# A change to a kernel

A Trainium2 kernel in Tile for eight cores. Each change is traced through the code before it is run; then its result is given, and at the end why.

## The inputs

From the reference program:

~~~python
D_MODEL = 2048
BATCH = 1
SEQ = 256
DEPTH = 1
CHUNK = 64
EPS = 1e-6
NEG_INF = -1e30
GMLP_BLOCK = 128
GMLP_GROUPS = 8
GMLP_WIDTH = 1024
GMLP_GROUP_DIM = GMLP_WIDTH // GMLP_GROUPS
ATT_HEADS = 16
ATT_HEAD_DIM = 64
ATT_WIDTH = ATT_HEADS * ATT_HEAD_DIM
LEFT_CHUNKS = 8
BAND = LEFT_CHUNKS + 1
MAX_REL = 256
N_BRANCH = 2
IN_COLS = 2 * GMLP_WIDTH + 3 * ATT_WIDTH + N_BRANCH * D_MODEL
N_GROUPS = 4
EXPERTS_PER_GROUP = 8
TOP_K = 2
D_EXPERT = 512
N_MOD = 6
kernel_name = 'hybrid_gmlp_bandattn_hmoe_adaln'
_drawn_inputs = setup_float32
def setup_float32(seed: int = 0) -> dict:
    key = jax.random.key(0)
    ks = jax.random.split(key, 24)
    f32 = jnp.float32
    L, D = DEPTH, D_MODEL
    def nrm(k, shape, scale):
        return jax.random.normal(k, shape, f32) * scale
    return {
        'x': nrm(ks[0], (BATCH, SEQ, D), 1.0),
        'c': nrm(ks[1], (BATCH, D), 1.0),
        'ada_w': nrm(ks[2], (L, D, N_MOD * D), 0.5 * D ** -0.5),
        'ada_b': nrm(ks[3], (L, N_MOD * D), 0.02),
        'norm1_g': 1.0 + nrm(ks[4], (L, D), 0.1),
        'w_in': nrm(ks[5], (L, D, IN_COLS), D ** -0.5),
        'gmlp_ln_g': 1.0 + nrm(ks[6], (L, GMLP_WIDTH), 0.1),
        'gmlp_ln_b': nrm(ks[7], (L, GMLP_WIDTH), 0.02),
        'gmlp_w_s': nrm(ks[8], (L, GMLP_GROUPS, GMLP_BLOCK, GMLP_BLOCK), GMLP_BLOCK ** -0.5),
        'gmlp_b_s': 1.0 + nrm(ks[9], (L, GMLP_GROUPS, GMLP_BLOCK), 0.1),
        'rel_bias': nrm(ks[10], (L, ATT_HEADS, 2 * MAX_REL + 1), 0.5),
        'w_branch_a': nrm(ks[11], (L, GMLP_WIDTH, D), GMLP_WIDTH ** -0.5),
        'w_branch_b': nrm(ks[12], (L, ATT_WIDTH, D), ATT_WIDTH ** -0.5),
        'w_out': nrm(ks[13], (L, D, D), D ** -0.5),
        'norm2_g': 1.0 + nrm(ks[14], (L, D), 0.1),
        'w_group': nrm(ks[15], (L, D, N_GROUPS), D ** -0.5),
        'w_expert': nrm(ks[16], (L, N_GROUPS, D, EXPERTS_PER_GROUP), D ** -0.5),
        'w1': nrm(ks[17], (L, N_GROUPS, EXPERTS_PER_GROUP, D, D_EXPERT), D ** -0.5),
        'w3': nrm(ks[18], (L, N_GROUPS, EXPERTS_PER_GROUP, D, D_EXPERT), D ** -0.5),
        'w2': nrm(ks[19], (L, N_GROUPS, EXPERTS_PER_GROUP, D_EXPERT, D), D_EXPERT ** -0.5),
        'final_g': 1.0 + nrm(ks[20], (D,), 0.1),
    }
def setup_float32(seed=0):
    import zlib
    import numpy as np
    out = dict(_drawn_inputs(seed))
    spreads = {}
    factors = {'ada_b': 2.756,
     'gmlp_ln_g': 4.019,
     'gmlp_ln_b': 30.306,
     'gmlp_b_s': 4.245,
     'rel_bias': 3.328}
    for name, (base, spread) in spreads.items():
        noise = np.random.default_rng([zlib.crc32(name.encode()), seed]).standard_normal(out[name].shape)
        drawn = base * np.exp(spread * noise) if base else spread * noise
        out[name] = jnp.asarray(drawn.astype(out[name].dtype))
    for name, factor in factors.items():
        out[name] = (out[name] * factor).astype(out[name].dtype)
    return out
def setup_inputs():
    return {k: jnp.asarray(v).astype(jnp.bfloat16) for k, v in setup_float32(0).items()}
~~~

## The kernel

This version passes the check below.

~~~python
import contextlib
import concourse.bass as bass
from concourse import mybir
from concourse.masks import make_identity
G = [list(range(8))]
F32 = mybir.dt.float32
BF = mybir.dt.bfloat16
ALU = mybir.AluOpType
AF = mybir.ActivationFunctionType
AX = mybir.AxisListType
EPS = 1e-6
DEPTH = 3
BUFS = 25
CAP = 128
WIN = 80
NEG = -1e30
def input_shard_spec():
    ax = ("core_a", "core_b", "hbm")
    pair = ("core_a", "core_b")
    return {
        "c": (None, ax),
        "ada_w": (None, ax, None),
        "norm2_g": (None, ax),
        "gmlp_ln_g": (None, pair),
        "gmlp_ln_b": (None, pair),
        "gmlp_w_s": (None, pair, None, None),
        "gmlp_b_s": (None, pair, None),
        "rel_bias": (None, pair, None),
        "w_branch_a": (None, None, ax),
        "w_branch_b": (None, None, ax),
        "w_out": (None, None, ax),
        "w_group": (None, ax, None),
        "w_expert": (None, None, ax, None),
        "w1": (None, None, ax, None, None),
        "w3": (None, None, ax, None, None),
        "w2": (None, None, ax, None, None),
        "final_g": (ax,),
    }
class Stream:
    def __init__(self, tc, pool, bufs):
        self.tc, self.nc, self.pool, self.bufs = tc, tc.nc, pool, bufs
        self.srcs, self.tiles, self.used, self.gone, self.dmas = [], [], 0, set(), []
    def load(self, dst, src):
        d = self.nc.sync.dma_start(out=dst, in_=src)
        if len(self.dmas) >= DEPTH:
            self.tc.add_manual_dep(d.ins, self.dmas[-DEPTH].ins.name, mybir.DependencyInfo(mybir.DependencyClass.Sync, mybir.DependencyReason.DATA), reason="queue depth")
        self.dmas.append(d)
    def add(self, shape, src, cut=1):
        self.srcs.append((shape, src, cut))
        return len(self.srcs) - 1
    def pump(self):
        while len(self.tiles) < len(self.srcs) and len(self.tiles) < self.used + self.bufs:
            shape, src, cut = self.srcs[len(self.tiles)]
            t = self.pool.tile(shape, BF, name=f"w{len(self.tiles)}", tag="w")
            n = shape[1] // cut
            for i in range(cut):
                sl = slice(i * n, (i + 1) * n)
                self.load(t[:, sl], src[:, sl])
            self.tiles.append(t)
    def get(self, i):
        assert i < len(self.tiles), (i, len(self.tiles))
        return self.tiles[i]
    def done(self, i):
        self.gone.add(i)
        while self.used in self.gone:
            self.used += 1
        self.pump()
def kernel(tc, ins, outs):
    nc = tc.nc
    out = outs[0]
    pid = nc.sync.partition_id()
    pv = nc.vector.partition_id()
    V, A, P_, GP = nc.vector, nc.scalar, nc.tensor, nc.gpsimd
    ET = mybir.EngineType
    with contextlib.ExitStack() as st:
        wpool = st.enter_context(tc.tile_pool(name="w", bufs=BUFS))
        sb = st.enter_context(tc.tile_pool(name="sb", bufs=1))
        ps = st.enter_context(tc.tile_pool(name="ps", bufs=8, space=bass.MemoryType.PSUM))
        st.enter_context(tc.manual_schedule(engines={ET.SP, ET.PE, ET.DVE, ET.Activation}))
        def T(shape, dt=F32, name=None, bufs=1, tag=None):
            return sb.tile(shape, dt, name=name, tag=tag or name, bufs=bufs)
        def PS(shape, dt=F32, name="p"):
            return ps.tile(shape, dt, name=name, tag="ps")
        def xchg(dst, src, name, rearrange=None):
            with tc.collective(replica_groups=G, shared_outs=[dst], sems=1, stream=name) as cc:
                (recv,) = cc.sems
                kw = {"rearrange": "R p S f -> S p R f"} if rearrange else {"repeat": "R p f -> S p R f"}
                cc.remote_dma_broadcast_einops(dst, src, remote_sem=recv, **kw)
                cc.wait_inc(recv, 16, acquire=[dst])
        ws = Stream(tc, wpool, BUFS)
        x, ada, win = ins["x"], ins["ada_w"], ins["w_in"]
        xt = T([128, 2, 2048], BF, "xt", tag="b8", bufs=3)
        for tt in range(2):
            ws.load(xt[:, tt, :], x[0, tt * 128:(tt + 1) * 128, :])
        def adat(i):
            return ws.add([128, 2, 1024], ada[0, :, i * 1024:(i + 1) * 1024].rearrange("(k p) f -> p k f", p=128))
        odd = pid % 2
        def wcol(base, step):
            c = bass.ds((pid // 2) * 256 + base + odd * step, 256)
            return [ws.add([128, 8, 256], win[0, h * 1024:(h + 1) * 1024, c].rearrange("(k p) f -> p k f", p=128)) for h in range(2)]
        adaA = [adat(i) for i in range(4)]
        wv, wq, wk = wcol(1024, 3072), wcol(0, 2048), wcol(3072, 0)
        wgt = [ws.add([128, 8, 256], win[0, h * 1024:(h + 1) * 1024, bass.ds(pid * 256 + b, 256)].rearrange("(k p) f -> p k f", p=128))
               for b in (5120, 7168) for h in range(2)]
        wa = ws.add([128, 8, 256], ins["w_branch_a"][0].rearrange("(k p) f -> p k f", p=128))
        wb = ws.add([128, 8, 256], ins["w_branch_b"][0].rearrange("(k p) f -> p k f", p=128))
        wo = [ws.add([128, 8, 256], ins["w_out"][0, h * 1024:(h + 1) * 1024, :].rearrange("(k p) f -> p k f", p=128)) for h in range(2)]
        adaB = [adat(i) for i in range(4, 10)]
        adaC = [adat(i) for i in range(10, 12)]
        ew = []
        for g in range(4):
            w1t = [ws.add([128, 4, 512], ins["w1"][0, g, 0, h * 512:(h + 1) * 512, :].rearrange("(k p) f -> p k f", p=128)) for h in range(4)]
            w3t = [ws.add([128, 4, 512], ins["w3"][0, g, 0, h * 512:(h + 1) * 512, :].rearrange("(k p) f -> p k f", p=128)) for h in range(4)]
            w2t = [ws.add([128, 2048], ins["w2"][0, g, 0, h * 128:(h + 1) * 128, :]) for h in range(4)]
            ew.append((w1t, w3t, w2t))
        ws.pump()
        rows = T([116, 128], BF, "rows")
        crow = T([2, 128], BF, "crow")
        A.dma_start(out=crow[:], in_=ins["c"][0].rearrange("(n f) -> n f", f=128))
        A.dma_start(out=rows[0:96, :], in_=ins["ada_b"][0].rearrange("(n f) -> n f", f=128))
        A.dma_start(out=rows[96:112, :], in_=ins["norm1_g"][0].rearrange("(n f) -> n f", f=128))
        A.dma_start(out=rows[112:114, :], in_=ins["norm2_g"][0].rearrange("(n f) -> n f", f=128))
        idf = T([128, 128], F32, "idf")
        make_identity(nc, idf[:])
        mhalf = T([128, 2], F32, "mhalf")
        GP.memset(mhalf[:], -0.5)
        one1 = T([128, 1], F32, "one1")
        V.memset(one1[:], 1.0)
        wsrc = T([128, 512], BF, "wsrc")
        V.memset(wsrc[:], 0.0)
        onesb = T([128, 128], BF, "onesb")
        V.memset(onesb[:], 1.0)
        onesf = T([128, 128], F32, "onesf")
        V.memset(onesf[:], 1.0)
        idb = T([128, 128], BF, "idb")
        V.tensor_copy(idb[:], idf[:])
        dum = T([128, 1], F32, "dum")
        A.activation(dum[:], one1[:], AF.Gelu)
        def rsqrt(dst, src):
            GP.tensor_tensor(out=dst, in0=src, in1=mhalf[:], op=ALU.pow)
        def warm(n):
            p = PS([128, 512], F32, "warm")
            for _ in range(n):
                P_.matmul(p[:], lhsT=wsrc[:, 0:128], rhs=wsrc[:], start=True, stop=True)
        pcT = PS([128, 2], BF, "pcT")
        P_.transpose(pcT[:], crow[:], idb[0:2, 0:2])
        th = T([128, 2], F32, "th")
        A.activation(th[:], pcT[:], AF.Tanh, scale=0.5)
        ch = T([128, 2], F32, "ch")
        V.tensor_scalar(ch[:], pcT[:], 0.5, None, op0=ALU.mult)
        cs = T([128, 2], BF, "cs")
        V.scalar_tensor_tensor(cs[:], in0=th[:], scalar=1.0, in1=ch[:], op0=ALU.add, op1=ALU.mult)
        rp = PS([128, 116], BF, "rp")
        P_.transpose(rp[:], rows[:], idb[0:116, 0:116])
        vecs = T([128, 116], F32, "vecs")
        V.tensor_copy(vecs[:, 0:114], rp[:, 0:114])
        ab8 = T([128, 96], F32, "ab8")
        V.tensor_scalar(ab8[:], vecs[:, 0:96], 0.125, None, op0=ALU.mult)
        ss = T([128, 2], F32, "ss")
        scr = T([128, 2048], BF, "scr", tag="b4", bufs=4)
        scr1 = T([128, 2048], BF, "scr1", tag="b4", bufs=4)
        scr2 = T([128, 256], BF, "scr2")
        A.activation(scr[:], xt[:, 0, :], AF.Square, accum_out=ss[:, 0:1])
        V.scalar_tensor_tensor(scr1[:], in0=xt[:, 1, :], scalar=1.0, in1=xt[:, 1, :], op0=ALU.mult, op1=ALU.mult, accum_out=ss[:, 1:2])
        rin = T([128, 2], F32, "rin")
        V.tensor_scalar(rin[:], ss[:], 1.0 / 2048, EPS, op0=ALU.mult, op1=ALU.add)
        rstd1 = T([128, 2], F32, "rstd1")
        rsqrt(rstd1[:], rin[:])
        xn = T([128, 2, 2048], BF, "xn", tag="b8", bufs=3)
        for tt in range(2):
            V.tensor_scalar(xn[:, tt, :], xt[:, tt, :], rstd1[:, tt:tt + 1], None, op0=ALU.mult)
        xo = T([128, 2, 256], BF, "xo")
        V.tensor_copy(xo[:], xt[:, :, bass.ds(pv * 256, 256)])
        psA = PS([128, 32], F32, "psA")
        def mvA(i):
            w = ws.get(adaA[i])
            for j in range(8):
                m = i * 8 + j
                for k in range(2):
                    P_.matmul(psA[:, m:m + 1], lhsT=w[:, k, j * 128:(j + 1) * 128], rhs=cs[:, k:k + 1], start=k == 0, stop=k == 1)
            ws.done(adaA[i])
        hT0 = T([128, 16, 256], BF, "hT0", tag="b8", bufs=3)
        def xposes(q):
            tp = PS([128, 4, 256], BF, "tp")
            for j in range(4):
                for tt in range(2):
                    k = q * 4 + j
                    P_.transpose(tp[:, j, tt * 128:(tt + 1) * 128], xn[:, tt, k * 128:(k + 1) * 128], idb[:])
            if q % 2:
                A.copy(hT0[:, q * 4:q * 4 + 4, :], tp[:])
            else:
                V.tensor_copy(hT0[:, q * 4:q * 4 + 4, :], tp[:])
        mvA(0)
        mvA(1)
        mvA(2)
        xposes(0)
        xposes(1)
        mvA(3)
        mAs = T([128, 32], F32, "mAs")
        V.tensor_tensor(out=mAs[:], in0=psA[:], in1=ab8[:, 0:32], op=ALU.add)
        xposes(2)
        xposes(3)
        mAr = T([128, 8, 32], F32, "mAr")
        xchg(mAr[:], mAs[:], "modA")
        wsp = T([128, 2, 128], BF, "wsp")
        GP.dma_start(out=wsp[:], in_=ins["gmlp_w_s"][0].rearrange("g t s -> t g s"))
        lng = T([128, 256], BF, "lng")
        GP.dma_start(out=lng[:], in_=ins["gmlp_ln_g"][0].partition_broadcast(128))
        lnb = T([128, 256], BF, "lnb")
        GP.dma_start(out=lnb[:], in_=ins["gmlp_ln_b"][0].partition_broadcast(128))
        H = T([128, 4, 256], BF, "H", tag="s1")
        rb = ins["rel_bias"][0, 0:4, :]
        GP.dma_start(out=H[:], in_=bass.AP(rb.tensor, rb.offset + 129, [[1, 128], [513, 4], [1, 256]]))
        bsb = T([128, 2, 128], BF, "bsb")
        GP.dma_start(out=bsb[:], in_=ins["gmlp_b_s"][0].partition_broadcast(128))
        alt = T([128, 2, 8], F32, "alt")
        GP.memset(alt[:], 0.0)
        GP.memset(alt[:, 0, 0:8:2], 1.0)
        GP.memset(alt[:, 1, 1:8:2], 1.0)
        J = T([128, 128], BF, "J")
        GP.memset(J[:], 0.0)
        GP.affine_select(out=J[:], in_=J[:], compare_op=ALU.not_equal, fill=1.0, base=-127, pattern=[[1, 128]], channel_multiplier=1)
        U = T([128, 128], BF, "U")
        GP.memset(U[:], 1.0)
        GP.affine_select(out=U[:], in_=U[:], compare_op=ALU.is_gt, fill=0.0, base=0, pattern=[[1, 128]], channel_multiplier=-1)
        iot = T([128, 128], BF, "iot")
        GP.iota(iot[:], pattern=[[1, 128]], base=1, channel_multiplier=0, allow_small_or_imprecise_dtypes=True)
        aT = [T([128, 4, 128], BF, f"aT{g}") for g in range(4)]
        for t in aT:
            GP.memset(t[:], 0.0)
        warm(8)
        mA = T([128, 32], F32, "mA")
        V.tensor_reduce(out=mA[:], in_=mAr[:].rearrange("p r f -> p f r"), axis=AX.X, op=ALU.add)
        A1 = T([128, 16], F32, "A1")
        V.scalar_tensor_tensor(A1[:], in0=mA[:, 16:32], scalar=1.0, in1=vecs[:, 96:112], op0=ALU.add, op1=ALU.mult)
        hT = T([128, 16, 256], BF, "hT", tag="b8", bufs=3)
        for k in range(16):
            if k % 4 == 3:
                A.activation(hT[:, k, :], hT0[:, k, :], AF.Identity, bias=mA[:, k:k + 1], scale=A1[:, k:k + 1])
            else:
                V.tensor_scalar(hT[:, k, :], hT0[:, k, :], A1[:, k:k + 1], mA[:, k:k + 1], op0=ALU.mult, op1=ALU.add)
        role = T([128, 2, 1], F32, "role")
        V.tensor_copy(role[:], alt[:, :, bass.ds(pv, 1)])
        isg, isa = role[:, 0], role[:, 1]
        def tokmajor(w, tt):
            p = PS([128, 256], F32, "ptm")
            for k in range(16):
                P_.matmul(p[:], lhsT=hT[:, k, tt * 128:(tt + 1) * 128], rhs=ws.get(w[k // 8])[:, k % 8, :], start=k == 0, stop=k == 15)
            return p
        def chmajor(w, hf):
            p = PS([128, 256], F32, "pcm")
            for k in range(16):
                P_.matmul(p[:], lhsT=ws.get(w[k // 8])[:, k % 8, hf * 128:(hf + 1) * 128], rhs=hT[:, k, :], start=k == 0, stop=k == 15)
            return p
        def gone(w):
            for i in w:
                ws.done(i)
        vg = T([128, 2, 256], F32, "vg", tag="s2")
        vb = T([128, 2, 256], BF, "vb")
        lst = T([128, 2, 2], F32, "lst")
        for tt in range(2):
            p = tokmajor(wv, tt)
            A.activation(vg[:, tt, :], p[:], AF.Gelu, accum_out=lst[:, tt, 0:1])
            V.tensor_copy(vb[:, tt, :], p[:])
            V.scalar_tensor_tensor(scr2[:], in0=vg[:, tt, :], scalar=1.0, in1=vg[:, tt, :], op0=ALU.mult, op1=ALU.mult, accum_out=lst[:, tt, 1:2])
        gone(wv)
        V.tensor_scalar(lst[:], lst[:], isg, None, op0=ALU.mult)
        lsr = T([128, 8, 4], F32, "lsr")
        xchg(lsr[:], lst[:].rearrange("p a b -> p (a b)"), "ln")
        V.memset(H[0:64, :, 0:64], NEG)
        qT = T([128, 2, 256], BF, "qT")
        kT = T([128, 2, 256], BF, "kT")
        ug = T([128, 2, 256], F32, "ug", tag="s3")
        for hf in range(2):
            p = chmajor(wq, hf)
            A.activation(ug[:, hf, :], p[:], AF.Gelu)
            V.tensor_scalar(qT[:, hf, :], p[:], 0.125, None, op0=ALU.mult)
        gone(wq)
        A.activation(dum[:], one1[:], AF.Exp)
        nmx = T([128, 4, 2], F32, "nmx")
        sme = T([128, 4, 2], F32, "sme")
        pex = T([128, 4, 384], BF, "pex")
        prb = T([128, 4, 384], BF, "prb")
        pT = T([128, 4, 3, 128], BF, "pT")
        tg = T([128, 4, 256], F32, "tg", tag="b4", bufs=4)
        QS = ((0, slice(0, 128)), (1, slice(128, 384)))
        def scores(h):
            hs = slice(h % 2 * 64, h % 2 * 64 + 64)
            sc = PS([128, 384], F32, "sc")
            for i, (q, kk, off) in enumerate(((0, 0, 0), (1, 0, 1), (1, 1, 0))):
                reg = sc[:, i * 128:(i + 1) * 128]
                P_.matmul(reg, lhsT=H[:, h, off * 128:(off + 1) * 128], rhs=J[:], start=True, stop=False)
                P_.matmul(reg, lhsT=qT[hs, h // 2, q * 128:(q + 1) * 128], rhs=kT[hs, h // 2, kk * 128:(kk + 1) * 128], start=False, stop=True)
            for qt, sl in QS:
                V.tensor_reduce(out=nmx[:, h, qt:qt + 1], in_=sc[:, sl], axis=AX.X, op=ALU.max, negate=True)
            for qt, sl in QS:
                A.activation(pex[:, h, sl], sc[:, sl], AF.Exp, bias=nmx[:, h, qt:qt + 1], accum_out=sme[:, h, qt:qt + 1])
        def probs(h):
            V.reciprocal(sme[:, h, :], sme[:, h, :])
            for qt, sl in QS:
                V.tensor_scalar(prb[:, h, sl], pex[:, h, sl], sme[:, h, qt:qt + 1], None, op0=ALU.mult)
        def turn(h):
            tpp = PS([128, 3, 128], BF, "tpp")
            for i in range(3):
                P_.transpose(tpp[:, i, :], prb[:, h, i * 128:(i + 1) * 128], idb[:])
            A.copy(pT[:, h], tpp[:])
        def gate(gi, dt):
            p = PS([128, 256], F32, "pg")
            for k in range(16):
                P_.matmul(p[:], lhsT=ws.get(wgt[gi * 2 + k // 8])[:, k % 8, dt * 128:(dt + 1) * 128], rhs=hT[:, k, :], start=k == 0, stop=k == 15)
            return p
        def values(hf):
            p = PS([128, 256], F32, "py")
            for h in (2 * hf, 2 * hf + 1):
                hs = slice(h % 2 * 64, h % 2 * 64 + 64)
                vs = slice(h * 64, h * 64 + 64)
                P_.matmul(p[hs, 0:128], lhsT=vb[:, 0, vs], rhs=pT[:, h, 0, :], start=True, stop=True)
                P_.matmul(p[hs, 128:256], lhsT=vb[:, 0, vs], rhs=pT[:, h, 1, :], start=True, stop=False)
                P_.matmul(p[hs, 128:256], lhsT=vb[:, 1, vs], rhs=pT[:, h, 2, :], start=False, stop=True)
            return p
        p = chmajor(wk, 0)
        V.tensor_copy(kT[:, 0, :], p[:])
        pk1 = chmajor(wk, 1)
        gone(wk)
        scores(0)
        scores(1)
        ls = T([128, 2, 2], F32, "ls")
        V.tensor_reduce(out=ls[:].rearrange("p a b -> p (a b)"), in_=lsr[:].rearrange("p r f -> p f r"), axis=AX.X, op=ALU.add)
        V.tensor_scalar(ls[:], ls[:], 1.0 / 1024, None, op0=ALU.mult)
        mu2 = T([128, 2], F32, "mu2")
        V.tensor_tensor(out=mu2[:], in0=ls[:, :, 0], in1=ls[:, :, 0], op=ALU.mult)
        var = T([128, 2], F32, "var")
        V.scalar_tensor_tensor(var[:], in0=ls[:, :, 1], scalar=EPS, in1=mu2[:], op0=ALU.add, op1=ALU.subtract)
        V.tensor_scalar(var[:], var[:], EPS, None, op0=ALU.max)
        rstdl = T([128, 2], F32, "rstdl")
        rsqrt(rstdl[:], var[:])
        V.tensor_copy(kT[:, 1, :], pk1[:])
        probs(0)
        pga = [gate(0, 0)]
        scores(2)
        scores(3)
        probs(1)
        turn(0)
        turn(1)
        vn = T([128, 2, 256], BF, "vn")
        V.tensor_scalar(vg[:, 1, :], vg[:, 1, :], ls[:, 1, 0:1], rstdl[:, 1:2], op0=ALU.subtract, op1=ALU.mult)
        GP.tensor_tensor(out=vg[:, 1, :], in0=vg[:, 1, :], in1=lng[:], op=ALU.mult)
        GP.tensor_tensor(out=vn[:, 1, :], in0=vg[:, 1, :], in1=lnb[:], op=ALU.add)
        V.scalar_tensor_tensor(vg[:, 0, :], in0=vg[:, 0, :], scalar=ls[:, 0, 0:1], in1=lng[:], op0=ALU.subtract, op1=ALU.mult)
        V.scalar_tensor_tensor(vn[:, 0, :], in0=vg[:, 0, :], scalar=rstdl[:, 0:1], in1=lnb[:], op0=ALU.mult, op1=ALU.add)
        WT = T([128, 2, 128], BF, "WT")
        wtp = PS([128, 2, 128], BF, "wtp")
        for g in range(2):
            P_.transpose(wtp[:, g, :], wsp[:, g, :], idb[:])
        V.tensor_copy(WT[:], wtp[:])
        V.memset(WT[64:128, :, 0:64], 0.0)
        pga.append(gate(0, 1))
        ws.done(wgt[0])
        ws.done(wgt[1])
        probs(2)
        probs(3)
        turn(2)
        turn(3)
        yt = T([128, 2, 256], F32, "yt", tag="s4")
        yy = T([128, 2, 256], BF, "yy")
        for g in range(2):
            pm = PS([128, 2, 128], F32, "pm")
            for nb in range(2):
                P_.matmul(pm[:, nb, :], lhsT=vn[:, nb, g * 128:(g + 1) * 128], rhs=WT[:, g, :], start=True, stop=True)
            V.tensor_tensor(out=yt[:, g, :].rearrange("p (a b) -> p a b", a=2), in0=pm[:], in1=bsb[:, g:g + 1, :].to_broadcast([128, 2, 128]), op=ALU.add)
        yr = []
        for g in range(2):
            V.scalar_tensor_tensor(yt[:, g, :], in0=yt[:, g, :], scalar=isg, in1=ug[:, g, :], op0=ALU.mult, op1=ALU.mult)
            py = values(g)
            V.scalar_tensor_tensor(yy[:, g, :], in0=py[:], scalar=isa, in1=yt[:, g, :], op0=ALU.mult, op1=ALU.add)
            yr.append(T([128, 8, 256], BF, f"yr{g}", tag="b4", bufs=4))
            xchg(yr[g][:], yy[:, g, :], f"yy{g}")
        for dt in range(2):
            A.activation(tg[:, dt, :], pga[dt][:], AF.Tanh, scale=0.5)
        Wr = T([128, 2, 36], BF, "Wr")
        GP.dma_start(out=Wr[:, :, 0:4], in_=ins["w_group"][0].rearrange("(k p) f -> p k f", p=128))
        for g in range(4):
            GP.dma_start(out=Wr[:, :, 4 + 8 * g:12 + 8 * g], in_=ins["w_expert"][0, g].rearrange("(k p) f -> p k f", p=128))
        fgb = T([128, 256], BF, "fgb")
        GP.dma_start(out=fgb[:], in_=ins["final_g"][:].partition_broadcast(128))
        for dt in range(2):
            p = gate(1, dt)
            A.activation(tg[:, 2 + dt, :], p[:], AF.Tanh, scale=0.5)
        ws.done(wgt[2])
        ws.done(wgt[3])
        warm(10)
        def branch(w, which, dt):
            p = PS([128, 256], F32, "pb")
            for i in range(8):
                hf, j = i // 4, i % 4
                k = j * 2 + hf
                P_.matmul(p[:], lhsT=w[:, k, dt * 128:(dt + 1) * 128], rhs=yr[hf][:, j * 2 + which, :], start=i == 0, stop=i == 7)
            return p
        t1 = T([128, 2, 256], F32, "t1")
        t2 = T([128, 2, 256], F32, "t2")
        pre = T([128, 512], BF, "pre")
        for dt in range(2):
            p = branch(ws.get(wb), 1, dt)
            V.scalar_tensor_tensor(t1[:, dt, :], in0=tg[:, 2 + dt, :], scalar=1.0, in1=p[:], op0=ALU.add, op1=ALU.mult)
        ws.done(wb)
        for dt in range(2):
            p = branch(ws.get(wa), 0, dt)
            V.scalar_tensor_tensor(t2[:, dt, :], in0=tg[:, dt, :], scalar=1.0, in1=p[:], op0=ALU.add, op1=ALU.mult)
            V.tensor_tensor(out=pre[:, dt * 256:(dt + 1) * 256], in0=t1[:, dt, :], in1=t2[:, dt, :], op=ALU.add)
        ws.done(wa)
        prer = T([128, 8, 512], BF, "prer", tag="b8", bufs=3)
        xchg(prer[:], pre[:], "pre")
        xoT = T([128, 2, 256], F32, "xoT")
        pxo = PS([128, 2, 256], BF, "pxo")
        for dt in range(2):
            for tt in range(2):
                P_.transpose(pxo[:, dt, tt * 128:(tt + 1) * 128], xo[:, tt, dt * 128:(dt + 1) * 128], idb[:])
        V.tensor_copy(xoT[:], pxo[:])
        def modB(tiles, m0, np_, name):
            pb_ = PS([128, 8, np_ * 2], F32, "ps" + name)
            for i, ti in enumerate(tiles):
                w = ws.get(ti)
                for j in range(8):
                    m = i * 8 + j
                    part, s, dt = m // 16, (m % 16) // 2, m % 2
                    for k in range(2):
                        P_.matmul(pb_[:, s, part * 2 + dt:part * 2 + dt + 1], lhsT=w[:, k, j * 128:(j + 1) * 128], rhs=cs[:, k:k + 1], start=k == 0, stop=k == 1)
                ws.done(ti)
            snd = T([128, 8, np_ * 2], F32, name + "s")
            V.tensor_tensor(out=snd[:].rearrange("p s (a t) -> p s a t", t=2), in0=pb_[:].rearrange("p s (a t) -> p s a t", t=2),
                            in1=ab8[:, m0:m0 + 16 * np_].rearrange("p (a s t) -> p s a t", s=8, t=2), op=ALU.add)
            rcv = T([128, 8, np_ * 2], F32, name + "r")
            xchg(rcv[:], snd[:], name, True)
            return rcv
        def modB2(rcv, np_, name):
            m = T([128, np_ * 2], F32, name)
            V.tensor_reduce(out=m[:], in_=rcv[:].rearrange("p r f -> p f r"), axis=AX.X, op=ALU.add)
            return m
        def wout(dt):
            p = PS([128, 256], F32, "po")
            for k in range(16):
                P_.matmul(p[:], lhsT=ws.get(wo[k // 8])[:, k % 8, dt * 128:(dt + 1) * 128],
                          rhs=prer[:, k // 2, (k % 2) * 256:(k % 2) * 256 + 256], start=k == 0, stop=k == 15)
            return p
        rB = modB(adaB, 32, 3, "mB")
        po = [wout(dt) for dt in range(2)]
        ws.done(wo[0])
        ws.done(wo[1])
        mB = modB2(rB, 3, "mB")
        g1h = T([128, 2], F32, "g1h")
        V.tensor_scalar(g1h[:], mB[:, 0:2], 0.5, None, op0=ALU.mult)
        A2 = T([128, 2], F32, "A2")
        V.scalar_tensor_tensor(A2[:], in0=mB[:, 4:6], scalar=1.0, in1=vecs[:, 112:114], op0=ALU.add, op1=ALU.mult)
        WrA = T([128, 2, 36], BF, "WrA")
        B2b = T([128, 2, 128], BF, "B2b")
        for dt in range(2):
            V.tensor_scalar(WrA[:, dt, :], Wr[:, dt, :], A2[:, dt:dt + 1], None, op0=ALU.mult)
            V.tensor_scalar(B2b[:, dt, :], onesf[:], mB[:, 2 + dt:3 + dt], None, op0=ALU.mult)
        lgs = T([128, 110], F32, "lgs")
        x2T = T([128, 2, 256], F32, "x2T", tag="s4")
        x2b = T([128, 2, 256], BF, "x2b")
        sq = T([128, 2, 256], BF, "sq")
        for dt in range(2):
            V.scalar_tensor_tensor(x2T[:, dt, :], in0=po[dt][:], scalar=g1h[:, dt:dt + 1], in1=xoT[:, dt, :], op0=ALU.mult, op1=ALU.add)
            A.copy(x2b[:, dt, :], x2T[:, dt, :])
            V.tensor_tensor(out=sq[:, dt, :], in0=x2T[:, dt, :], in1=x2T[:, dt, :], op=ALU.mult)
        pc = PS([128, 36], F32, "pc")
        for dt in range(2):
            P_.matmul(pc[:], lhsT=B2b[:, dt, :], rhs=Wr[:, dt, :], start=dt == 0, stop=dt == 1)
        A.copy(lgs[:, 74:110], pc[:])
        pl = PS([128, 2, 37], F32, "pl")
        for tt in range(2):
            for dt in range(2):
                P_.matmul(pl[:, tt, 0:36], lhsT=x2b[:, dt, tt * 128:(tt + 1) * 128], rhs=WrA[:, dt, :], start=dt == 0, stop=dt == 1)
            for dt in range(2):
                P_.matmul(pl[:, tt, 36:37], lhsT=sq[:, dt, tt * 128:(tt + 1) * 128], rhs=onesb[:, 0:1], start=dt == 0, stop=dt == 1)
        V.tensor_copy(lgs[:, 0:74], pl[:].rearrange("p a b -> p (a b)"))
        lgr = T([128, 8, 110], F32, "lgr")
        xchg(lgr[:], lgs[:], "lg")
        px2 = PS([128, 2, 256], F32, "px2")
        for tt in range(2):
            for dt in range(2):
                P_.transpose(px2[:, tt, dt * 128:(dt + 1) * 128], x2T[:, dt, tt * 128:(tt + 1) * 128], idf[:])
        x2 = T([128, 2, 256], F32, "x2")
        A.copy(x2[:], px2[:])
        A.activation(dum[:], one1[:], AF.Exp)
        rC = modB(adaC, 80, 1, "mC")
        warm(8)
        lg = T([128, 110], F32, "lg")
        V.tensor_reduce(out=lg[:], in_=lgr[:].rearrange("p r f -> p f r"), axis=AX.X, op=ALU.add)
        lgv = lg[:, 0:74].rearrange("p (t f) -> p t f", t=2)
        rin2 = T([128, 2], F32, "rin2")
        V.tensor_scalar(rin2[:], lgv[:, :, 36], 1.0 / 2048, EPS, op0=ALU.mult, op1=ALU.add)
        rstd2 = T([128, 2], F32, "rstd2")
        rsqrt(rstd2[:], rin2[:])
        L = T([128, 2, 36], F32, "L")
        xs = T([128, 2, 256], BF, "xs")
        for tt in range(2):
            V.scalar_tensor_tensor(L[:, tt, :], in0=lgv[:, tt, 0:36], scalar=rstd2[:, tt:tt + 1], in1=lg[:, 74:110], op0=ALU.mult, op1=ALU.add)
            A.activation(xs[:, tt, :], x2[:, tt, :], AF.Copy, scale=rstd2[:, tt:tt + 1])
        gmx = T([128, 2, 1], F32, "gmx")
        V.tensor_reduce(out=gmx[:], in_=L[:, :, 0:4], axis=AX.X, op=ALU.max)
        pen = T([128, 2, 4], F32, "pen")
        V.tensor_tensor(out=pen[:], in0=L[:, :, 0:4], in1=gmx[:].to_broadcast([128, 2, 4]), op=ALU.is_ge)
        V.tensor_scalar(pen[:], pen[:], 1.0, 1e30, op0=ALU.subtract, op1=ALU.mult)
        em = T([128, 2, 4, 8], F32, "em")
        V.tensor_tensor(out=em[:], in0=L[:, :, 4:36].rearrange("p t (g e) -> p t g e", g=4), in1=pen[:].unsqueeze(3).to_broadcast([128, 2, 4, 8]), op=ALU.add)
        top = T([128, 2, 8], F32, "top")
        emf = em[:].rearrange("p t g e -> p t (g e)")
        for tt in range(2):
            V.max(out=top[:, tt, :], in_=emf[:, tt, :])
        sel = T([128, 2, 32], BF, "sel")
        V.tensor_tensor(out=sel[:], in0=emf, in1=top[:, :, 1:2].to_broadcast([128, 2, 32]), op=ALU.is_ge)
        sel4 = sel[:].rearrange("p t (g e) -> p t g e", g=4)
        pp = PS([128, 2, 4, 8], F32, "pp")
        for tt in range(2):
            mms = [(pp[:, tt], U, sel4[:, tt])]
            if tt:
                mms.append((pp[:, tt], onesb, sel4[:, 0]))
            for tj in range(2):
                for g in range(3):
                    mms.append((pp[:, tt, g + 1:4, :], onesb, sel4[:, tj, g:g + 1, :].to_broadcast([128, 3 - g, 8])))
            for i, (o, l, r) in enumerate(mms):
                P_.matmul(o, lhsT=l[:], rhs=r, start=i == 0, stop=i == len(mms) - 1)
        pn = PS([128, 32], F32, "pn")
        for tt in range(2):
            P_.matmul(pn[:], lhsT=onesb[:], rhs=sel[:, tt, :], start=tt == 0, stop=tt == 1)
        pos4 = T([128, 2, 4, 8], F32, "pos4")
        V.scalar_tensor_tensor(pos4[:], in0=pp[:], scalar=1.0, in1=sel4, op0=ALU.add, op1=ALU.mult)
        posm = T([128, 16], F32, "posm")
        V.tensor_reduce(out=posm[:].rearrange("p (t e) -> p t e", t=2), in_=pos4[:].rearrange("p t g e -> p t e g"), axis=AX.X, op=ALU.max)
        Pm = T([128, 2, 8, 128], BF, "Pm", tag="b4", bufs=4)
        for hf in range(2):
            for tt in range(2):
                for r in range(hf * 4, hf * 4 + 4):
                    V.tensor_scalar(Pm[:, tt, r, :], iot[:], posm[:, tt * 8 + r:tt * 8 + r + 1], None, op0=ALU.is_equal)
        xd = T([128, 8, 2, 128], BF, "xd", tag="b4", bufs=4)
        for hf in range(2):
            for dt in range(2):
                p = PS([128, 4, 128], F32, "pd")
                for tt in range(2):
                    P_.matmul(p[:].rearrange("p a b -> p (a b)"), lhsT=xs[:, tt, dt * 128:(dt + 1) * 128],
                              rhs=Pm[:, tt, hf * 4:hf * 4 + 4, :].rearrange("p a b -> p (a b)"), start=tt == 0, stop=tt == 1)
                if dt:
                    A.activation(xd[:, hf * 4:hf * 4 + 4, dt, :], p[:], AF.Identity, bias=mB[:, 2 + dt:3 + dt], scale=A2[:, dt:dt + 1])
                else:
                    V.tensor_scalar(xd[:, hf * 4:hf * 4 + 4, dt, :], p[:], A2[:, dt:dt + 1], mB[:, 2 + dt:3 + dt], op0=ALU.mult, op1=ALU.add)
        XT = T([128, 8, 256], BF, "XT", tag="b4", bufs=4)
        xchg(XT[:], xd[:].rearrange("p s a b -> p s (a b)"), "xd", True)
        cnt = T([128, 4, 8], F32, "cnt")
        V.tensor_copy(cnt[:], pn[:].rearrange("p (g e) -> p g e", g=4))
        tot = T([128, 10], F32, "tot")
        V.tensor_reduce(out=tot[:, 0:8], in_=cnt[:].rearrange("p g e -> p e g"), axis=AX.X, op=ALU.add)
        V.tensor_reduce(out=tot[:, 8:9], in_=tot[:, 0:8], axis=AX.X, op=ALU.max)
        V.tensor_reduce(out=tot[:, 9:10], in_=cnt[:].rearrange("p g e -> p (g e)"), axis=AX.X, op=ALU.max)
        most = T([128, 1], F32, "most")
        V.scalar_tensor_tensor(most[:], in0=tot[:, 8:9], scalar=float(WIN - CAP), in1=tot[:, 9:10], op0=ALU.add, op1=ALU.max)
        offs = T([128, 4], F32, "offs")
        own = T([128, 4], F32, "own")
        V.tensor_copy(own[:].unsqueeze(2), cnt[:, :, bass.ds(pv, 1)])
        V.memset(offs[:, 0:1], 0.0)
        for g in range(3):
            V.tensor_tensor(out=offs[:, g + 1:g + 2], in0=offs[:, g:g + 1], in1=own[:, g:g + 1], op=ALU.add)
        V.tensor_scalar(offs[:], offs[:], float(CAP - WIN), None, op0=ALU.min)
        keep = T([128, 1], F32, "keep")
        V.memset(keep[:], 1.0)
        nums = T([128, 5], mybir.dt.int32, "nums")
        V.tensor_copy(nums[:, 0:4], offs[:])
        V.tensor_copy(nums[:, 4:5], most[:])
        mC = modB2(rC, 1, "mC")
        def gate2(name):
            dg = T([128, 2, 128], F32, "dg" + name, tag="dg")
            g = T([128, 256], F32, "g2b" + name, tag="g2b")
            p = PS([128, 256], F32, "pg2")
            for dt in range(2):
                V.tensor_scalar(dg[:, dt, :], idf[:], mC[:, dt:dt + 1], None, op0=ALU.mult)
                P_.matmul(p[:, dt * 128:(dt + 1) * 128], lhsT=onesf[:], rhs=dg[:, dt, :], start=True, stop=True)
            V.tensor_copy(g[:], p[:])
            return g
        def combine(name):
            E = T([128, 2, 36], F32, "E" + name)
            V.tensor_tensor(out=E[:, :, 0:32], in0=emf, in1=top[:, :, 0:1].to_broadcast([128, 2, 32]), op=ALU.subtract)
            V.tensor_tensor(out=E[:, :, 32:36], in0=L[:, :, 0:4], in1=gmx[:].to_broadcast([128, 2, 4]), op=ALU.subtract)
            A.activation(E[:], E[:], AF.Exp)
            den = T([128, 2, 2], F32, "den" + name)
            V.tensor_reduce(out=den[:, :, 1:2], in_=E[:, :, 32:36], axis=AX.X, op=ALU.add)
            V.tensor_tensor(out=E[:, :, 0:32], in0=E[:, :, 0:32], in1=sel[:], op=ALU.mult)
            V.tensor_reduce(out=den[:, :, 0:1], in_=E[:, :, 0:32], axis=AX.X, op=ALU.add)
            wgt_ = T([128, 2, 1], F32, "wgt_" + name)
            V.tensor_tensor(out=wgt_[:], in0=den[:, :, 0:1], in1=den[:, :, 1:2], op=ALU.mult)
            V.reciprocal(wgt_[:], wgt_[:])
            cmb = T([128, 2, 32], F32, "cmb" + name)
            V.tensor_tensor(out=cmb[:], in0=E[:, :, 0:32], in1=wgt_[:].to_broadcast([128, 2, 32]), op=ALU.mult)
            cmf = T([128, 2, 4, 1], F32, "cmf" + name)
            V.tensor_copy(cmf[:], cmb[:].rearrange("p t (g e) -> p t g e", g=4)[:, :, :, bass.ds(pv, 1)])
            return cmf
        def spill():
            room = [T([128, 2, 2048], BF, f"room{i}", tag="b8", bufs=3) for i in range(3)]
            def W(i, n):
                return room[i // 2][:, i % 2, :].rearrange("p (a b) -> p a b", a=n)
            wi = 0
            g2 = gate2("s")
            cmo = T([128, 2, 4], BF, "cmo")
            V.tensor_copy(cmo[:], combine("s")[:, :, :, 0])
            io2 = T([128, 128], F32, "io2")
            Po2 = T([128, 2, 1, 128], BF, "Po2")
            cw2 = T([128, 4], F32, "cw2")
            z2 = t2[:, 0, :]
            for half in range(2):
                GP.iota(io2[:], pattern=[[1, 128]], base=half * CAP + 1, channel_multiplier=0, allow_small_or_imprecise_dtypes=True)
                Pm2 = W(0, 16).rearrange("p (t r) f -> p t r f", t=2)
                for tt in range(2):
                    for r in range(8):
                        V.tensor_scalar(Pm2[:, tt, r, :], io2[:], posm[:, tt * 8 + r:tt * 8 + r + 1], None, op0=ALU.is_equal)
                xd2 = W(1, 16).rearrange("p (r t) f -> p r t f", r=8)
                for hf in range(2):
                    for dt in range(2):
                        p = PS([128, 4, 128], F32, "pd2")
                        for tt in range(2):
                            P_.matmul(p[:].rearrange("p a b -> p (a b)"), lhsT=xs[:, tt, dt * 128:(dt + 1) * 128],
                                      rhs=Pm2[:, tt, hf * 4:hf * 4 + 4, :].rearrange("p a b -> p (a b)"), start=tt == 0, stop=tt == 1)
                        V.tensor_scalar(xd2[:, hf * 4:hf * 4 + 4, dt, :], p[:], A2[:, dt:dt + 1], mB[:, 2 + dt:3 + dt], op0=ALU.mult, op1=ALU.add)
                XT2 = W(2, 8)
                xchg(XT2, xd2.rearrange("p s a b -> p s (a b)"), f"xd2{half}", True)
                V.tensor_copy(Po2[:], Pm2[:, :, bass.ds(pv, 1), :])
                pcw2 = PS([128, 4], F32, "pcw2")
                for tt in range(2):
                    P_.matmul(pcw2[:], lhsT=Po2[:, tt, 0, :], rhs=cmo[:, tt, :], start=tt == 0, stop=tt == 1)
                V.tensor_copy(cw2[:], pcw2[:])
                PT2 = W(3, 16).rearrange("p (r t) f -> p r t f", r=8)
                for q in range(2):
                    tp2 = PS([128, 4, 2, 128], BF, "tp3")
                    for r in range(4):
                        for tt in range(2):
                            P_.transpose(tp2[:, r, tt, :], Pm2[:, tt, q * 4 + r, :], idb[:])
                    V.tensor_copy(PT2[:, q * 4:q * 4 + 4], tp2[:])
                Y2 = [PS([128, 512], F32, f"Z{n}") for n in range(4)]
                for g in range(4):
                    pu2 = []
                    for w in ("w1", "w3"):
                        p = PS([128, 512], F32, "up2")
                        for h in range(4):
                            t = W(4 + wi % 2, 4)
                            wi += 1
                            GP.dma_start(out=t, in_=ins[w][0, g, 0, h * 512:(h + 1) * 512, :].rearrange("(k p) f -> p k f", p=128))
                            for j in range(4):
                                k = h * 4 + j
                                P_.matmul(p[:], lhsT=XT2[:, k // 2, (k % 2) * 128:(k % 2) * 128 + 128], rhs=t[:, j, :], start=k == 0, stop=k == 15)
                        pu2.append(p)
                    sa2 = t1[:].rearrange("p a b -> p (a b)")
                    A.activation(sa2, pu2[0][:], AF.Silu)
                    act2 = pex[:].rearrange("p a b -> p (a b)")[:, 0:512]
                    V.scalar_tensor_tensor(act2, in0=pu2[1][:], scalar=cw2[:, g:g + 1], in1=sa2, op0=ALU.mult, op1=ALU.mult)
                    tpa = PS([128, 4, 128], BF, "tpa2")
                    for j in range(4):
                        P_.transpose(tpa[:, j, :], act2[:, j * 128:(j + 1) * 128], idb[:])
                    aT2 = prb[:].rearrange("p a b -> p (a b)")[:, 0:512].rearrange("p (k f) -> p k f", k=4)
                    V.tensor_copy(aT2, tpa[:])
                    for k in range(4):
                        t = W(4 + wi % 2, 1)[:, 0, :]
                        wi += 1
                        GP.dma_start(out=t, in_=ins["w2"][0, g, 0, k * 128:(k + 1) * 128, :])
                        for n in range(4):
                            P_.matmul(Y2[n][:], lhsT=aT2[:, k, :], rhs=t[:, n * 512:(n + 1) * 512], start=g == 0 and k == 0, stop=g == 3 and k == 3)
                ysd2 = W(1, 8)
                for n in range(4):
                    V.tensor_copy(ysd2[:, 2 * n:2 * n + 2, :].rearrange("p a b -> p (a b)"), Y2[n][:])
                yrv2 = W(2, 8)
                xchg(yrv2, ysd2, f"y2{half}", True)
                for tt in range(2):
                    pz2 = PS([128, 256], F32, "pz2")
                    for r in range(8):
                        P_.matmul(pz2[:], lhsT=PT2[:, r, tt, :], rhs=yrv2[:, r, :], start=r == 0, stop=r == 7)
                    V.tensor_tensor(out=z2, in0=pz2[:], in1=g2[:], op=ALU.mult)
                    V.tensor_tensor(out=x2[:, tt, :], in0=x2[:, tt, :], in1=z2, op=ALU.add)
            V.memset(keep[:], 0.0)
        full = nc.values_load(nums[0:1, 4:5], min_val=0, max_val=256)
        with tc.If(full > WIN):
            spill()
        first = [nc.values_load(nums[0:1, g:g + 1], engines=(ET.PE, ET.DVE), min_val=0, max_val=CAP - WIN) for g in range(4)]
        warm(4)
        cmf = combine("")
        A.activation(dum[:], one1[:], AF.Silu)
        V.tensor_scalar(cmf[:], cmf[:], keep[:], None, op0=ALU.mult)
        Po = T([128, 2, 1, 128], BF, "Po")
        V.tensor_copy(Po[:], Pm[:, :, bass.ds(pv, 1), :])
        PoC = T([128, 2, 4, 128], BF, "PoC", tag="s1")
        for tt in range(2):
            for g in range(4):
                V.tensor_scalar(PoC[:, tt, g, :], Po[:, tt, 0, :], cmf[:, tt, g, :], None, op0=ALU.mult)
        def slotweights():
            pcw = PS([128, 4, 128], F32, "pcw")
            for tt in range(2):
                P_.matmul(pcw[:], lhsT=onesb[:], rhs=PoC[:, tt], start=tt == 0, stop=tt == 1)
            cwB = T([128, 4, 128], F32, "cwB", tag="s2")
            V.tensor_copy(cwB[:], pcw[:])
            return cwB
        Y = [PS([128, 512], F32, f"Y{n}") for n in range(4)]
        for g in range(4):
            w1t, w3t, w2t = ew[g]
            win = bass.ds(first[g], WIN)
            def up(wt, name):
                p = PS([128, 4, WIN], F32, name)
                for k in range(16):
                    for f in range(4):
                        P_.matmul(p[:, f, :], lhsT=ws.get(wt[k // 4])[:, k % 4, f * 128:(f + 1) * 128],
                                  rhs=XT[:, k // 2, bass.ds(first[g] + (k % 2) * 128, WIN)], start=k == 0 and f == 0, stop=k == 15 and f == 3)
                    if k % 4 == 3:
                        ws.done(wt[k // 4])
                return p
            pa1 = up(w1t, "pa1")
            sa = T([128, 4, WIN], F32, "sa", bufs=2)
            A.activation(sa[:], pa1[:], AF.Silu)
            if g == 0:
                cwB = slotweights()
                PT = T([128, 8, 2, 128], BF, "PT", tag="b4", bufs=4)
                for q in range(2):
                    tp2 = PS([128, 4, 2, 128], BF, "tp2")
                    for r in range(4):
                        for tt in range(2):
                            P_.transpose(tp2[:, r, tt, :], Pm[:, tt, q * 4 + r, :], idb[:])
                    V.tensor_copy(PT[:, q * 4:q * 4 + 4], tp2[:])
                g2b = gate2("")
            V.tensor_tensor(out=sa[:], in0=sa[:], in1=cwB[:, g:g + 1, win].to_broadcast([128, 4, WIN]), op=ALU.mult)
            pb1 = up(w3t, "pb1")
            V.tensor_tensor(out=aT[g][:, :, win], in0=pb1[:], in1=sa[:], op=ALU.mult)
            for k in range(4):
                w = ws.get(w2t[k])
                for n in range(4):
                    P_.matmul(Y[n][:], lhsT=aT[g][:, k, :], rhs=w[:, n * 512:(n + 1) * 512], start=g == 0 and k == 0, stop=g == 3 and k == 3)
                ws.done(w2t[k])
        ysd = T([128, 8, 256], BF, "ysd", tag="b4", bufs=4)
        for n in range(4):
            (V.tensor_copy if n % 2 else A.copy)(ysd[:, 2 * n:2 * n + 2, :].rearrange("p a b -> p (a b)"), Y[n][:])
        warm(8)
        yrv = T([128, 8, 256], BF, "yrv", tag="b4", bufs=4)
        xchg(yrv[:], ysd[:], "y", True)
        x3 = T([128, 2, 256], F32, "x3", tag="s3")
        ot = T([128, 2, 8, 256], BF, "ot", tag="b8", bufs=3)
        FR = []
        for tt in range(2):
            pz = PS([128, 256], F32, "pz")
            for r in range(8):
                P_.matmul(pz[:], lhsT=PT[:, r, tt, :], rhs=yrv[:, r, :], start=r == 0, stop=r == 7)
            fin = T([128, 129], F32, f"fin{tt}")
            V.tensor_tensor(out=x3[:, tt, :], in0=pz[:], in1=g2b[:], op=ALU.mult)
            V.tensor_tensor(out=x3[:, tt, :], in0=x3[:, tt, :], in1=x2[:, tt, :], op=ALU.add)
            A.activation(scr2[:], x3[:, tt, :], AF.Square, accum_out=fin[:, 128:129])
            V.tensor_tensor(out=fin[:, 0:128].bitcast(BF), in0=x3[:, tt, :], in1=fgb[:], op=ALU.mult)
            finr = T([128, 8, 129], F32, f"finr{tt}", tag="b8", bufs=3)
            xchg(finr[:], fin[:], f"fin{tt}")
            FR.append(finr)
        for tt in range(2):
            finr = FR[tt]
            sf = T([128, 2], F32, f"sf{tt}")
            V.tensor_reduce(out=sf[:, 0:1], in_=finr[:, :, 128:129].rearrange("p r f -> p f r"), axis=AX.X, op=ALU.add)
            V.tensor_scalar(sf[:, 0:1], sf[:, 0:1], 1.0 / 2048, EPS, op0=ALU.mult, op1=ALU.add)
            GP.tensor_tensor(out=sf[:, 1:2], in0=sf[:, 0:1], in1=mhalf[:, 0:1], op=ALU.pow)
            V.tensor_scalar(ot[:, tt], finr[:, :, 0:128].bitcast(BF), sf[:, 1:2], None, op0=ALU.mult)
            nc.sync.dma_start(out=out[0, tt * 128:(tt + 1) * 128, :], in_=ot[:, tt].rearrange("p r f -> p (r f)"))
~~~

## The check

Each version is built for the chip and then run in the instruction-level simulator with its race detector on. The run must end, and the outputs must be finite and agree with the reference within bounds. A version can fail by a data race, a semaphore race, a deadlock, NaN or inf, wrong values, a read of memory that it has not written, or a refusal by the build. The simulator fills memory that was never written with NaN and refuses most reads of bytes that still belong to an earlier tile. Tile gives a tile its slot at its first write; tiles of one tag take their slots in the order in which the code first writes them, while other ready work may be reordered; a deadlock over slots is found when the kernel is built.

## Change 1, to the kernel above

~~~diff
--- before.py
+++ after.py
@@ -130,6 +130,10 @@
         V.memset(wsrc[:], 0.0)
         onesb = T([128, 128], BF, "onesb")
         V.memset(onesb[:], 1.0)
+        eights = T([128, 128], BF, "eights")
+        V.memset(eights[:], 640.0 / WIN)
+        fives = T([128, 128], BF, "fives")
+        V.memset(fives[:], 640.0 / CAP)
         onesf = T([128, 128], F32, "onesf")
         V.memset(onesf[:], 1.0)
         idb = T([128, 128], BF, "idb")
@@ -485,7 +489,7 @@
         A.copy(x2[:], px2[:])
         A.activation(dum[:], one1[:], AF.Exp)
         rC = modB(adaC, 80, 1, "mC")
-        warm(8)
+        warm(24)
         lg = T([128, 110], F32, "lg")
         V.tensor_reduce(out=lg[:], in_=lgr[:].rearrange("p r f -> p f r"), axis=AX.X, op=ALU.add)
         lgv = lg[:, 0:74].rearrange("p (t f) -> p t f", t=2)
@@ -522,15 +526,20 @@
                     mms.append((pp[:, tt, g + 1:4, :], onesb, sel4[:, tj, g:g + 1, :].to_broadcast([128, 3 - g, 8])))
             for i, (o, l, r) in enumerate(mms):
                 P_.matmul(o, lhsT=l[:], rhs=r, start=i == 0, stop=i == len(mms) - 1)
-        pn = PS([128, 32], F32, "pn")
-        for tt in range(2):
-            P_.matmul(pn[:], lhsT=onesb[:], rhs=sel[:, tt, :], start=tt == 0, stop=tt == 1)
+        pn = PS([128, 40], F32, "pn")
+        for i, (o, l, r) in enumerate([(pn[:, 0:32], eights, sel[:, tt, :]) for tt in range(2)]
+                                      + [(pn[:, 32:40], fives, sel4[:, tt, g]) for tt in range(2) for g in range(4)]):
+            P_.matmul(o, lhsT=l[:], rhs=r, start=i == 0, stop=i == 9)
+        warm(4)
         pos4 = T([128, 2, 4, 8], F32, "pos4")
         V.scalar_tensor_tensor(pos4[:], in0=pp[:], scalar=1.0, in1=sel4, op0=ALU.add, op1=ALU.mult)
         posm = T([128, 16], F32, "posm")
         V.tensor_reduce(out=posm[:].rearrange("p (t e) -> p t e", t=2), in_=pos4[:].rearrange("p t g e -> p t e g"), axis=AX.X, op=ALU.max)
         Pm = T([128, 2, 8, 128], BF, "Pm", tag="b4", bufs=4)
+        most = T([128, 1], mybir.dt.int32, "most")
         for hf in range(2):
+            if hf:
+                V.tensor_reduce(out=most[:], in_=pn[:], axis=AX.X, op=ALU.max)
             for tt in range(2):
                 for r in range(hf * 4, hf * 4 + 4):
                     V.tensor_scalar(Pm[:, tt, r, :], iot[:], posm[:, tt * 8 + r:tt * 8 + r + 1], None, op0=ALU.is_equal)
@@ -547,26 +556,6 @@
                     V.tensor_scalar(xd[:, hf * 4:hf * 4 + 4, dt, :], p[:], A2[:, dt:dt + 1], mB[:, 2 + dt:3 + dt], op0=ALU.mult, op1=ALU.add)
         XT = T([128, 8, 256], BF, "XT", tag="b4", bufs=4)
         xchg(XT[:], xd[:].rearrange("p s a b -> p s (a b)"), "xd", True)
-        cnt = T([128, 4, 8], F32, "cnt")
-        V.tensor_copy(cnt[:], pn[:].rearrange("p (g e) -> p g e", g=4))
-        tot = T([128, 10], F32, "tot")
-        V.tensor_reduce(out=tot[:, 0:8], in_=cnt[:].rearrange("p g e -> p e g"), axis=AX.X, op=ALU.add)
-        V.tensor_reduce(out=tot[:, 8:9], in_=tot[:, 0:8], axis=AX.X, op=ALU.max)
-        V.tensor_reduce(out=tot[:, 9:10], in_=cnt[:].rearrange("p g e -> p (g e)"), axis=AX.X, op=ALU.max)
-        most = T([128, 1], F32, "most")
-        V.scalar_tensor_tensor(most[:], in0=tot[:, 8:9], scalar=float(WIN - CAP), in1=tot[:, 9:10], op0=ALU.add, op1=ALU.max)
-        offs = T([128, 4], F32, "offs")
-        own = T([128, 4], F32, "own")
-        V.tensor_copy(own[:].unsqueeze(2), cnt[:, :, bass.ds(pv, 1)])
-        V.memset(offs[:, 0:1], 0.0)
-        for g in range(3):
-            V.tensor_tensor(out=offs[:, g + 1:g + 2], in0=offs[:, g:g + 1], in1=own[:, g:g + 1], op=ALU.add)
-        V.tensor_scalar(offs[:], offs[:], float(CAP - WIN), None, op0=ALU.min)
-        keep = T([128, 1], F32, "keep")
-        V.memset(keep[:], 1.0)
-        nums = T([128, 5], mybir.dt.int32, "nums")
-        V.tensor_copy(nums[:, 0:4], offs[:])
-        V.tensor_copy(nums[:, 4:5], most[:])
         mC = modB2(rC, 1, "mC")
         def gate2(name):
             dg = T([128, 2, 128], F32, "dg" + name, tag="dg")
@@ -674,11 +663,19 @@
                     V.tensor_tensor(out=z2, in0=pz2[:], in1=g2[:], op=ALU.mult)
                     V.tensor_tensor(out=x2[:, tt, :], in0=x2[:, tt, :], in1=z2, op=ALU.add)
             V.memset(keep[:], 0.0)
-        full = nc.values_load(nums[0:1, 4:5], min_val=0, max_val=256)
-        with tc.If(full > WIN):
+        own = T([128, 4], F32, "own")
+        V.tensor_scalar(own[:].unsqueeze(2), pn[:, 0:32].rearrange("p (g e) -> p g e", g=4)[:, :, bass.ds(pv, 1)], WIN / 640.0, None, op0=ALU.mult)
+        keep = T([128, 1], F32, "keep")
+        V.memset(keep[:], 1.0)
+        full = nc.values_load(most[0:1, 0:1], min_val=0, max_val=2048)
+        with tc.If(full > 640):
             spill()
-        first = [nc.values_load(nums[0:1, g:g + 1], engines=(ET.PE, ET.DVE), min_val=0, max_val=CAP - WIN) for g in range(4)]
-        warm(4)
+        offs = T([128, 3], F32, "offs")
+        V.tensor_copy(offs[:, 0:1], own[:, 0:1])
+        for g in range(2):
+            V.tensor_tensor(out=offs[:, g + 1:g + 2], in0=offs[:, g:g + 1], in1=own[:, g + 1:g + 2], op=ALU.add)
+        nums = T([128, 3], mybir.dt.int32, "nums")
+        V.tensor_scalar(nums[:], offs[:], float(CAP - WIN), None, op0=ALU.min)
         cmf = combine("")
         A.activation(dum[:], one1[:], AF.Silu)
         V.tensor_scalar(cmf[:], cmf[:], keep[:], None, op0=ALU.mult)
@@ -698,13 +695,14 @@
         Y = [PS([128, 512], F32, f"Y{n}") for n in range(4)]
         for g in range(4):
             w1t, w3t, w2t = ew[g]
-            win = bass.ds(first[g], WIN)
+            first = nc.values_load(nums[0:1, g - 1:g], engines=(ET.PE, ET.DVE), min_val=0, max_val=CAP - WIN) if g else 0
+            win = bass.ds(first, WIN)
             def up(wt, name):
                 p = PS([128, 4, WIN], F32, name)
                 for k in range(16):
                     for f in range(4):
                         P_.matmul(p[:, f, :], lhsT=ws.get(wt[k // 4])[:, k % 4, f * 128:(f + 1) * 128],
-                                  rhs=XT[:, k // 2, bass.ds(first[g] + (k % 2) * 128, WIN)], start=k == 0 and f == 0, stop=k == 15 and f == 3)
+                                  rhs=XT[:, k // 2, bass.ds(first + (k % 2) * 128, WIN)], start=k == 0 and f == 0, stop=k == 15 and f == 3)
                     if k % 4 == 3:
                         ws.done(wt[k // 4])
                 return p
~~~

### Trace

**Step 1. The hunks.**
- Hunk 1: two SBUF tiles `eights` (640/80 = 8.0) and `fives` (640/128 = 5.0), [128, 128] bf16, each filled by `V.memset`.
- Hunk 2: `warm(8)` becomes `warm(24)` after `modB(adaC, ...)`; one PSUM tile, tag "ps".
- Hunk 3: `pn` grows from 32 to 40 fp32 columns and takes ten matmuls; `warm(4)` follows; `most` becomes an int32 [128, 1] tile that `V.tensor_reduce` writes straight from `pn`, between the two halves of `Pm`.
- Hunk 4: `cnt`, `tot`, the old `most`, `offs`, `own`, `keep` and `nums` leave.
- Hunk 5: `own` and `keep` return before the `tc.If`, `offs` and `nums` after it with three columns; the threshold is 640; one `warm(4)` leaves.
- Hunk 6: `first` is loaded per group, and is the Python integer 0 for g = 0.

**Step 2. Values in the new `pn`.** The list has 2 + 8 = 10 entries, so `stop=i == 9` falls on the last. i = 0 writes `pn[:, 0:32]` with start. The Trainium skill (PSUM) states that such a matmul clears the written-bits of the whole 2 KiB bank over the quadrants written, leaving data alone. i = 1 adds to columns 0-31. i = 2 writes columns 32-39, whose bits are clear, so it overwrites; i = 3 to 9 add. Does any later start cut into these sums? `start=i == 0` is the only one in this bank, and the matmuls run in order on one engine. Columns 0-31 hold 8 × count, columns 32-39 hold 5 × the sum of an expert column over both token tiles and four groups. All are small integers, and 8.0, 5.0 and the 0/1 of `sel` are exact in bf16.

**Step 3. Shapes and writers.** `sel4[:, tt, g]` is [128, 8] against `pn[:, 32:40]`; `sel[:, tt, :]` is [128, 32]. `sel4` and `sel` are written by DVE beforehand. `eights` and `fives` are written near the start by memset. The comprehension variables `tt` and `g` do not leak. Forty fp32 are 160 bytes, within a bank.

**Step 4. The overflow test.** The old test was max(total − 48, each) > 80, which means total > 128 or each > 80. The new one is max(8·each, 5·total) > 640: each > 80 or total > 128. The same predicate. With 256 tokens the largest value is 2048, which is `max_val=2048`. The result is a whole number, so fp32 to int32 loses nothing.

**Step 5. Is `most` a legal instruction?** One PSUM input, int32 SBUF output, free-axis max. The skill allows VectorE any PSUM read at element alignment. A maximum accumulates no rounding, so a low-precision check has no sum to object to; the exact text of the builder's check is not printed. Some risk stays here.

**Step 6. PSUM slots and the longer life of `pn`.** `pn` was read last by `cnt`; now its last reader is `own`, before the `If`. In PE order the tiles are `pp`, `pn`, `warm`, then four `pd`: seven of eight slots even if nothing were freed. `pp` is freed by `pos4`, the `pd` tiles by their evacuations. `own` needs nothing from a later PE instruction, so `pn` is released before `spill()`, whose peak is four `Z`, two `up2`, one `tpa2` = 7. In the main path, `Y` takes four, with `pa1`, `pcw`, `tp2`, `pg2` or `pb1` in turn, as before. Could PE and DVE wait on each other around `most`? DVE does `Pm` for hf = 0, then waits for `pn`, whose matmuls precede the first `pd` on PE and need only `sel`. No cycle.

**Step 7. `own`.** `pn[:, 0:32]` viewed as [128, 4, 8] and indexed with `bass.ds(pv, 1)` gives [128, 4, 1], matching `own[:].unsqueeze(2)`. Offsets are whole fp32 elements, so the read is aligned, from PSUM to SBUF on DVE. Times 80/640 = 0.125 turns 8·count back into count.

**Step 8. `keep` and the branch.** `spill` names `keep` as a closure; it is bound before `spill()` is called. `V.memset(keep[:], 1.0)` precedes the `If`, the 0.0 lies inside, and `cmf` reads it afterwards, all on DVE in program order. `own` is written outside and read after the branch, and nothing inside touches it.

**Step 9. Offsets by hand.** `offs[0] = own[0]`; g = 0 gives own0 + own1; g = 1 adds own2. Formerly columns 1, 2 and 3 held exactly these and column 0 held 0. `nums` is min(·, 48) in int32. Group 0 uses 0; group 1 reads `nums[0]`, group 2 `nums[1]`, group 3 `nums[2]`. Is the off-by-one closed? `nums[0:1, g - 1:g]` for g = 3 is column 2, the last. No read passes the end. The largest window end is 48 + 80 = 128 in `aT` and 48 + 128 + 80 = 256 in `XT`.

**Step 10. Engines that use `first`.** `XT` slices are read by PE, `cwB` windows are read and `aT` windows written by DVE; ACT reads `pa1` statically. `engines=(ET.PE, ET.DVE)` covers both. The loads wait for `nums`, written by DVE before `cmf`, so ahead of group 0's DVE work. `up` is called within the iteration that binds `first`. For g = 0, `bass.ds(0, 80)` and `bass.ds(128, 80)` have integer starts; a plain slice of a constant, 0-80 and 128-208.

**Step 11. Space.** Summed with 32-byte rounding: the w pool 25 × 4096 = 102400, b8 24576, b4 16384, the remaining sb tiles 66368, total 209728 bytes before. The change adds 512 and removes `cnt` (128) and `tot` (64): 210048 against about 212,800. It fits.

**Step 12. Extra warm-ups.** `warm(24)` and the new `warm(4)` read `wsrc`, written early, and write a bank nobody reads, each matmul with start and stop. The removed `warm(4)` had no reader either. No wait went with it.

**Step 13. Weighing.** No fault has been found. The riskiest new access is the long-lived read of `pn` by `most` and `own`; the single `start=i == 0` and its place before the `If` close it. The remaining doubt is the builder's view of an int32 reduction and of integer starts in `bass.ds`. The forecast is a pass.

Verdict before the run: it passes the check (chance of passing: 86 in 100).

### Result

The version passed the check.

## Why change 1 passed

A near version deadlocked:

~~~text
concourse.bass_interp.DeadlockException: Deadlock detected!
Tile pg2_1253 (needed by I-1247, BassTileConditionalBlock from kernel.py::669) is waiting for a slot of tag 'ps' of pool 'ps' (bufs=8); only 1 of that tag's slots is held (by pn_1167), but this control-flow block can't start until as many are free as its body uses.
If the tiles on a line above must be live at the same time, raise bufs= for their tag or give some of them another tag.
Core 0, ins I-2037, InstTensorScalarPtr from kernel.py::672 deadlocked waiting for instruction I-1247, BassTileConditionalBlock from kernel.py::669 to start in instruction I-2037
[cut]
~~~

From that version to this one:

~~~diff
--- before.py
+++ after.py
@@ -664,4 +664,6 @@
                     V.tensor_tensor(out=x2[:, tt, :], in0=x2[:, tt, :], in1=z2, op=ALU.add)
             V.memset(keep[:], 0.0)
+        own = T([128, 4], F32, "own")
+        V.tensor_scalar(own[:].unsqueeze(2), pn[:, 0:32].rearrange("p (g e) -> p g e", g=4)[:, :, bass.ds(pv, 1)], WIN / 640.0, None, op0=ALU.mult)
         keep = T([128, 1], F32, "keep")
         V.memset(keep[:], 1.0)
@@ -669,6 +671,4 @@
         with tc.If(full > 640):
             spill()
-        own = T([128, 4], F32, "own")
-        V.tensor_scalar(own[:].unsqueeze(2), pn[:, 0:32].rearrange("p (g e) -> p g e", g=4)[:, :, bass.ds(pv, 1)], WIN / 640.0, None, op0=ALU.mult)
         offs = T([128, 3], F32, "offs")
         V.tensor_copy(offs[:, 0:1], own[:, 0:1])
~~~

The risky point is that `pn` now lives until `own` is computed from it; previously `cnt` copied it out long before the branch. The passing version places `V.tensor_scalar(own[:].unsqueeze(2), pn[:, 0:32]...` before `with tc.If(full > 640):`. That is the last read of `pn`, so its slot of tag "ps" can be returned before the branch.

The near version reads `pn` after `spill()`. Its message gives the rule: the conditional block cannot start until as many slots are free as its body uses, and only one of the 8 was held, by `pn_1167`. Seven free slots were therefore not enough, so the body claims all 8. The slot of `pn` is returned only after the read, InstTensorScalarPtr I-2037, which is the `own` line; that read waits for block I-1247, and I-1247 waits for the slot. The cycle closes whatever the branch would have decided.

The two versions differ only in the place of these two `own` lines. The rest holds by the code: one `start=i == 0` in the bank of `pn`, max(8·each, 5·total) > 640 equal to the old test, and offsets shifted by one column with group 0 at 0.

On a chip. No chip run of this version is shown, and a pass in the simulator leaves that open.

The trace in hindsight. The forecast was right. Steps 6 and 13 decided it: `own` reads `pn` before the `If`, so its slot is free for the branch.

One number in step 6 is false as the block's demand: "whose peak is four `Z`, two `up2`, one `tpa2` = 7". It was meant as tiles live at once (in fact six: both `up2` are read out before `tpa2` is written); the near version's message shows 7 free slots do not suffice, so the block claims 8. On the trace's figure, the near version would have fitted. The release before the branch carried the forecast, not the 7.

Recounted and correct: the 66368 bytes, 210048 of about 212,800, the 2048 bound, window ends 128 and 256. Steps 5 and 13 left the int32 maximum and the integer starts open, a guess about the builder; the run settles both for the checker.

To carry over. When a PSUM tile's last read moves near a `tc.If` whose body draws on the same pool tag, check that the read comes before the branch: the block waits for every slot its body uses, which can exceed the count of tiles live at once.
